# A change to a kernel

A Trainium2 kernel in raw Bass. Each change is traced through the code before it is run; then its result is given, and at the end why.

## The inputs

From the reference program:

~~~python
D_MODEL = 1024
BATCH = 1
SEQ = 512
DEPTH = 1
D_MIX = D_MODEL
D_REC = D_MIX // 2
D_ATT = D_MIX - D_REC
N_LRU_BLOCKS = 8
LRU_BLOCK = D_REC // N_LRU_BLOCKS
LRU_C = 8.0
CONV_WIDTH = 4
HEAD_DIM = 64
N_HEADS = D_ATT // HEAD_DIM
DILATED_PATTERNS = ((128, 1), (512, 4), (2048, 16))
ROPE_THETA = 10000.0
NORM_EPS = 1e-6
NEG_INF = -1e30
D_IN_PROJ = 2 * D_REC + 4 * D_ATT
SPLIT_IDX = (D_REC, 2 * D_REC, 2 * D_REC + D_ATT, 2 * D_REC + 2 * D_ATT, 2 * D_REC + 3 * D_ATT)
GRID_W = 64
CTX_LEN = 256
N_BRANCH = 3
BRANCH_WIDTH = D_MODEL // 2
POOL_WINDOWS = (2, 4, 8, 16)
POOL_GROUPS = len(POOL_WINDOWS)
POOL_GROUP_DIM = BRANCH_WIDTH // POOL_GROUPS
DIFF_HEAD_DIM = 64
DIFF_HEADS = BRANCH_WIDTH // (2 * DIFF_HEAD_DIM)
DIFF_V_DIM = 2 * DIFF_HEAD_DIM
DIFF_QK_WIDTH = DIFF_HEADS * 2 * DIFF_HEAD_DIM
DIFF_V_WIDTH = DIFF_HEADS * DIFF_V_DIM
ROPE_AXIS_FREQS = DIFF_HEAD_DIM // 4
Q_BLOCK = 128
RWKV_HEAD = 64
RWKV_HEADS = BRANCH_WIDTH // RWKV_HEAD
DECAY_LORA = 64
def setup_inputs(seed=0):
    out = dict(first_inputs(seed))
    for name, value in second_inputs(seed + 1).items():
        if name != "x":
            out[name + "_2"] = value
    return out
def setup_inputs(seed=0):
    import zlib
    import numpy as np
    out = dict(_drawn_inputs(seed))
    spreads = {}
    factors = {'conv_b': 3.531,
     'b_rg_a': 8.0,
     'b_rg_x': 8.0,
     'norm1_g_2': 4.24,
     'norm2_g_2': 3.234,
     'pool_scale_2': 3.405,
     'q_norm_g_2': 8.0,
     'k_norm_g_2': 8.0,
     'lambda_qk_2': 4.548,
     'subln_g_2': 27.596,
     'decay_w2_2': 6.55,
     'aaa_a0_2': 2.711,
     'aaa_a2_2': 3.628,
     'k_k_2': 22.417,
     'k_a_2': 3.399,
     'gn_w_2': 43.028,
     'gn_b_2': 64.0}
    for name, (base, spread) in spreads.items():
        noise = np.random.default_rng([zlib.crc32(name.encode()), seed]).standard_normal(out[name].shape)
        drawn = base * np.exp(spread * noise) if base else spread * noise
        out[name] = jnp.asarray(drawn.astype(out[name].dtype))
    for name, factor in factors.items():
        out[name] = (out[name] * factor).astype(out[name].dtype)
    return out
~~~

## The kernel

This version passes the check below. Parts that the changes do not touch are left out, as marked.

~~~python
import math
from contextlib import ExitStack
import numpy as np
import concourse.bass as bass
from concourse import mybir
F = mybir.dt.float32
I32 = mybir.dt.int32
U32 = mybir.dt.uint32
ALU = mybir.AluOpType
ACT = mybir.ActivationFunctionType
AX = mybir.AxisListType.X
D = 1024
S = 512
CTX = 256
NP = 16
NO = 8
# ... lines 17 to 21 left out
NCOL = 53100
# ... lines 23 to 62 left out
    def up(self, *name):
        self.n += 16
        self.at[name] = self.n
        return self.sem, 16
    def __getitem__(self, name):
        return self.sem, self.at.get(name if isinstance(name, tuple) else (name,), 0)
class Line:
# ... lines 70 to 74 left out
    def wait_ge(self, *tokens):
        for sem, value in tokens:
            if value > self.seen.get(id(sem), 0):
                self.seen[id(sem)] = value
                self.e.wait_ge(sem, value)
    def then_inc(self, *name):
        if not self.chain:
            self.ins.then_inc(self.sem, 1)
            self.n += 1
        assert self.dry or self.at[name] == self.n, name
        assert not self.dry or name not in self.at, name
        self.at[name] = self.n
        return self
    def mark(self, *name):
        self.at[name] = self.n
# ... lines 90 to 103 left out
    def dma(self, out, in_, signal, by_element=False):
        if by_element:
            self.e.dma_start(out, in_, allow_slow_non_contiguous=True).then_inc(*signal)
        else:
            self.e.dma_start(out, in_).then_inc(*signal)
    def gather(self, out, src, idx, signal):
        self.e.indirect_dma_start(out, None, src, bass.IndirectOffsetOnAxis(ap=idx, axis=0), bounds_check=S - 1, oob_is_err=False).then_inc(*signal)
# ... lines 111 to 113 left out
    def tt(self, out, a, b, op):
        self.begins()
        return self.ends(self.e.tensor_tensor(out, a, b, op))
    def ts(self, out, a, s1, s2, op0, op1=None):
        self.begins()
        if s2 is None:
            return self.ends(self.e.tensor_scalar(out, a, s1, None, op0))
        return self.ends(self.e.tensor_scalar(out, a, s1, s2, op0, op1))
# ... lines 122 to 130 left out
    def zero(self, out, value=0.0):
        self.begins()
        return self.ends(self.e.memset(out, value))
# ... lines 134 to 151 left out
    def act(self, out, a, func, **kw):
        self.begins()
        return self.ends(self.e.activation(out, a, func, **kw))
    def mm(self, out, lhs, rhs, start, stop):
        return self.ends(self.e.matmul(out, lhs, rhs, start=start, stop=stop))
    def tr(self, out, a, ident):
        return self.ends(self.e.transpose(out, a, ident))
# ... lines 159 to 194 left out
    def __init__(self, tile, n, top=0):
        self.t, self.n, self.top = tile, n, top
    def get(self, w, dt=None, **dims):
        a = self.t[:, self.top:self.top + w]
        self.top += w
        assert self.top <= self.n, (self.top, self.n)
        if dt is not None:
            a = a.bitcast(dt)
        if dims:
            names = " ".join(dims)
            a = a.rearrange(f"p ({names}) -> p {names}", **dims)
        return a
# ... lines 207 to 222 left out
class Stream:
    def __init__(self, bufs, counts, order):
        self.bufs, self.counts = bufs, counts
        self.slot = {c: n % len(bufs) for n, c in enumerate(order)}
        self.before = {c: order[n - len(bufs)] for n, c in enumerate(order) if n >= len(bufs)}
    def buf(self, c):
        return self.bufs[self.slot[c]]
    def count(self, c):
        return self.counts[self.slot[c]]
    def landed(self, c):
        return self.count(c)["w", c]
MAIN_CHUNKS = [0, 1, 2, 3, 6, 7, 8, 9, 10, 11, 4, 5, *range(14, 24), 12, 13, 24, 25, *range(26, 34), *range(40, 45)]
# ... lines 235 to 246 left out
def build(nc, T_):
# ... lines 248 to 255 left out
    fd = internal("fd", (S, D))
    out_rows = T_["out"].rearrange("o s d -> (o s) d")
    out_d = T_["out"].rearrange("o (t p) d -> p (o t) d", p=128)
    x_in = T_["x"].rearrange("o (t p) d -> p (o t) d", p=128)
    ctx_in = T_["ctx_2"].rearrange("o (t p) d -> p (o t) d", p=128)
    fdv = fd.rearrange("(t p) d -> p t d", p=128)
    ctx = ExitStack()
    with ctx:
        A_ = ctx.enter_context(nc.sbuf_tensor("arena", [128, NCOL], F))
        PSUM = ctx.enter_context(nc.psum_tensor("psum", [128, 8, 512], F))
        def sem(n):
            return ctx.enter_context(nc.semaphore(n))
        T, V, A, G, Y = Line(sem("s_pe"), False), Line(sem("s_dve"), True), Line(sem("s_act"), True), \
            Line(sem("s_pool"), True), Line(sem("s_sp"), False)
        ps = Psum(PSUM)
        counts = []
        def dma(name):
            counts.append(Count(sem("d_" + name)))
            return counts[-1]
        d_par, d_cst, d_x, d_bias, d_lnc, d_pos, d_wbd, d_na = [
            dma(n) for n in ("par", "cst", "x", "bias", "lnc", "pos", "wbd", "na")]
# ... lines 277 to 284 stand in the diff
        d_sp, d_kr, d_gw = [dma(f"sp{i}") for i in range(3)], [dma("kr0"), dma("kr1")], [dma(f"gw{i}") for i in range(3)]
        d_b4 = [dma("b40"), dma("b41")]
        d_gs, d_gl = dma("gs"), [dma(f"gl{i}") for i in range(8)]
        ar = Arena(A_, NCOL)
        wbufs = [ar.get(4096) for _ in range(3)]
        W = Stream(wbufs, [dma(f"w{i}") for i in range(3)], MAIN_CHUNKS)
        cst, par, eps = ar.get(NCONST), ar.get(NPARAM), ar.get(4)
        cs, lamc, iov, iovn = ar.get(256, k=8, v=32), ar.get(1), ar.get(16, I32), ar.get(1, I32)
        C = {n: cst[:, a:b] for n, (a, b) in CONSTS.items()}
        P = {n: par[:, a:b] for n, (a, b) in COLS.items()}
        ident, ones = C["ident"], C["ones"]
        mark0 = ar.top
        X, HT = ar.get(4096, t=4, d=1024), ar.get(4096, k=8, s=512)
        base = ar.top
        r0 = ar.get(4096)
        sg = r0[:, 0:24]
        bias = ar.get(14 * 128)
# ... lines 302 to 304 left out
        ht1 = [r0[:, 1024 * i:1024 * (i + 1)] for i in range(4)]
        XA, XC = ar.get(2064, m=4, s=516), ar.get(2048, m=4, s=512)
        dead = Arena(A_, 0, ar.top)
# ... lines 308 to 324 left out
        ar.top = base + 2048
        small = ar.get(64)
        mark2 = ar.top
# ... lines 328 to 342 left out
        ar.top = mark2
# ... lines 344 to 354 left out
        ar.top = mark4
# ... lines 356 to 364 left out
        class Rec:
            def __init__(self, d):
# ... lines 367 to 372 left out
                tt, ti, xb = g_(512, h=8, n=64), g_(512), g_(512)
# ... lines 374 to 392 left out
            def part(self, t, n, c):
                return (R[:, :, 128 * (c - 2):128 * (c - 1)], K[:, :, c4(c)], KK[:, :, c4(c)])[t] if n == 0 else self.own[t]
        c4 = lambda n: slice(128 * n, 128 * n + 128)
        recs = [Rec(d) for d in range(2)]
        GO, GP3 = ar.get(512), [ar.get(512, k=4, n=128) for _ in range(3)]
        b01_top = mark2 + 10240 + SMALL + 8192
        assert b01_top >= mark4
        ar.top = b01_top
        B01, MG = ar.get(4096, b=2, m=4, s=512), ar.get(4096, m=8, s=512)
        gt = [HT[:, i, :] for i in range(8)]
        early = W.buf(42)[:, 0:2048].rearrange("p (m s) -> p m s", m=4)
        br = [early, B01[:, 1], B2]
        ar.top = mark2 + 10240
# ... lines 406 to 413 left out
        grp, sm_, pg, dif, exd, g1_, g2_ = [ar.get(4) for _ in range(7)]
        gex = ar.get(16, t=4, e=4)
        OVi, OVx, cnt, ov, o1, onesr = [ar.get(32) for _ in range(6)]
        EID, EB = ar.get(16), ar.get(32)
        SUM = ar.get(160, t=5, e=32)
        TOK, IDX = ar.get(4, I32), ar.get(NB, I32)
        keep = ar.top
# ... lines 421 to 453 stand in the diff
        wk = lambda c: W.buf(c).rearrange("p (k n) -> p k n", k=8)
        wq = lambda c: W.buf(c).rearrange("p (k n) -> p k n", k=4)
        q4 = lambda b: b.rearrange("p (q s) -> p q s", q=4)
        def load(c):
            if c in W.before:
                Y.wait_ge(T["w", W.before[c]])
            Y.dma(W.buf(c), T_["w"][c], W.count(c).up("w", c))
# ... lines 461 to 464 left out
        def modulation_row(j):
            T.wait_ge(V["cs"], W.landed(j), *ps.take(ALL8, "mr", j))
            modulation_blocks(ps["mr", j], wk(j), range(8))
            T.then_inc("w", j)
        def modulation_columns(j):
            T.wait_ge(A["mr", j], d_cst["cst"], *ps.take(ALL8, "mc", j))
            T.tr(ps["mc", j][:, 0:128], mrow[j % 3], ident)
            T.then_inc("mc", j)
        def turn8(name, n, h, ring):
            for half in range(2):
                T.wait_ge(*ps.take(ring, name, n, half))
                b = ps[name, n, half]
                for q in range(4):
                    T.tr(b[:, c4(q)], h[:, c4(4 * half + q)], ident)
                T.then_inc(name, n, half)
        def turn8_act(name, n, dst, i):
            A.wait_ge(T[name, n, 0])
            A.act(dst[:, 0:4, c4(i)], q4(ps[name, n, 0]), ACT.Copy).then_inc(name, n, 0)
            ps.free(A.last(), name, n, 0)
        def turn8_dve(name, n, dst, i):
            V.wait_ge(T[name, n, 1])
            V.cp(dst[:, 4:8, c4(i)], q4(ps[name, n, 1])).then_inc(name, n, 1)
# ... lines 487 to 507 left out
        def pre_scalar():
            def row(j):
# ... lines 510 to 512 left out
                A.act(mrow[j % 3], ps["mr", j][:, 0:128], ACT.Copy).then_inc("mr", j)
# ... lines 514 to 522 left out
            A.act(small1[:, 12:16], small1[:, 0:4], ACT.Sqrt, bias=eps[:, 0:1], scale=1.0 / D).then_inc("sq1")
# ... lines 524 to 533 left out
        def pre_vector():
# ... lines 535 to 541 left out
            V.zero(eps[:, 2:3], value=0.0).then_inc("eps")
# ... lines 543 to 549 left out
            for i in range(4):
                V.ts(ht1[i], X[:, i, :], small1[:, 24 + i:25 + i], None, ALU.mult).then_inc("n1", i)
# ... lines 552 to 571 left out
        def proj1_tensor():
# ... lines 573 to 578 left out
            for t, (c, m) in enumerate(PROJ1):
                T.wait_ge(W.landed(c), *ps.take(ALL8, "p1", c, m))
# ... lines 581 to 592 left out
        def proj1_scalar():
# ... lines 594 to 598 left out
            for t, (c, m) in enumerate(PROJ1):
# ... lines 600 to 602 left out
                if c == 6:
                    A.act(XA[:, m, 4:516], b, ACT.Copy).then_inc("xa", m)
# ... lines 605 to 607 left out
                elif c == 10:
                    A.wait_ge(V["yan"])
                    A.act(VN[:, m, :], b, ACT.Copy).then_inc("v1", m)
# ... lines 611 to 663 left out
        def ada_tensor(j, q, ring):
            c = ada_chunk(j)
            if q == 0:
                T.wait_ge(W.landed(c), *ps.take(ring, "ada", j))
# ... lines 668 to 670 left out
        def ada_vector(j):
            V.wait_ge(T["w", ada_chunk(j)], d_bias["bias"])
# ... lines 673 to 676 left out
            V.tt(mrow[j % 3], ps["ada", j][:, 0:128], bias[:, c4(j - 4)], ALU.add).then_inc("ada", j)
# ... lines 678 to 707 left out
        def lru_scalar(t):
            m = t - 1
            if 0 <= m < 4:
# ... lines 711 to 717 left out
                A.act(s_, r_, ACT.Tanh, scale=lw[6][:, m:m + 1]).then_inc("th", m)
# ... lines 719 to 723 left out
            if t == 8:
                A.wait_ge(V["ya", 3])
                for m in range(4):
                    A.act(squares[m], XC[:, m, :], ACT.Square).then_inc("rsq", m)
            if t == 10:
                A.wait_ge(T["rs"])
                A.act(norm, ps["rs"], ACT.Sqrt, bias=eps[:, 0:1], scale=1.0 / 512).then_inc("rsr")
# ... lines 731 to 813 left out
        def att_scalar():
            for x in range(len(IT1) + 3):
# ... lines 816 to 824 left out
                if 0 <= x - 2 < len(IT1):
# ... lines 826 to 829 left out
                    A.act(PTb[(x - 2) % 2][:, 0:n], ps["pt1", x - 2][:, 0:n], ACT.Copy).then_inc("pt1", x - 2)
                    ps.free(A.last(), "pt1", x - 2)
                if 0 <= x - 3 < len(IT1) and IT1[x - 3][1] == 7:
# ... lines 833 to 835 left out
                    A.act(st1[:, 44 + i:45 + i], st1[:, 40 + i:41 + i], ACT.Sqrt, bias=eps[:, 0:1],
                          scale=1.0 / 512).then_inc("yr", i)
        def att_gated_vector(i):
            V.wait_ge(T["yt", i])
            V.cp(YBT[:, :, c4(i)], q4(ps["yt", i])).then_inc("ybt", i)
# ... lines 841 to 875 left out
        def out1_sync():
# ... lines 877 to 879 left out
            Y.wait_ge(T["pv1", 31], V["yb", 3], V["yan"], A["yr", 3], *mods_stored(9))
# ... lines 881 to 894 left out
        def out1_tensor():
            T.wait_ge(V["yan"])
            for i in range(4):
                if i == 1:
                    att_gated_tensor(3)
                for hf in range(2):
                    T.wait_ge(W.landed(12 + hf), V["ybt", i], *ps.take(ALL8, "mix", i, hf))
# ... lines 902 to 913 left out
            T.wait_ge(W.landed(26), A["f2", 2, 0], V["f2", 2, 1], *ps.take(ALL8, "p2", "pool", 0))
# ... lines 915 to 921 left out
        def out1_scalar():
            def rms(x, n):
                A.act(sq2, x, ACT.Square, accum_out=nst[:, n:n + 1])
                A.act(nst[:, 16 + n:17 + n], nst[:, n:n + 1], ACT.Sqrt, bias=eps[:, 0:1], scale=1.0 / D).then_inc("nst", n)
            A.wait_ge(T["pv1", 31], V["yb", 3])
            for i in range(4):
# ... lines 928 to 932 left out
                A.act(msb[i % 2][:, 0:512], ps["mix", i, 0], ACT.Copy).then_inc("mix", i)
# ... lines 934 to 943 left out
        def out1_vector():
# ... lines 945 to 954 left out
            for i in range(4):
# ... lines 956 to 966 left out
                V.tt(X[:, i, :], X[:, i, :], mx, ALU.add).then_inc("x1", i)
# ... lines 968 to 999 left out
        def proj2_tensor():
# ... lines 1001 to 1015 left out
            for n, m in TILES2:
                c = CHUNK2[n]
                if (n, m) != ("pool", 0):
                    T.wait_ge(W.landed(c), *ps.take(ALL8, "p2", n, m))
# ... lines 1020 to 1033 left out
        def proj2_scalar():
            def normed(n, m):
# ... lines 1036 to 1041 left out
                A.act(sq_of[n](m), ps["p2", n, m][:, 0:w], ACT.Square).then_inc("sq", n, m)
                yield
                A.wait_ge(T["bs", n, m])
                A.act(sq_of[n](m), ps["bs", n, m][:, 0:w], ACT.Sqrt, bias=eps[:, 0:1], scale=1.0 / 64).then_inc("rt", n, m)
# ... lines 1046 to 1048 left out
            for n, m in TILES2:
                if n == "pool":
                    A.wait_ge(T["p2", n, m], V["pz"])
                    A.act(PP[:, m, 8:520], ps["p2", n, m], ACT.Copy).then_inc("pool", m)
# ... lines 1053 to 1057 left out
                elif n == "v":
                    A.wait_ge(T["p2", n, m])
                    A.act(VD[:, m, :], ps["p2", n, m], ACT.Copy).then_inc("v2", m)
# ... lines 1061 to 1066 left out
        def proj2_vector():
            def pooled(m):
# ... lines 1069 to 1072 left out
                src, step, n, j = u, 1, 528, 0
                while step < w:
# ... lines 1075 to 1077 left out
                    src, n, step, j = dst, n2_, step * 2, j + 1
# ... lines 1079 to 1086 left out
            def normed(n, m):
                w, raw, sq = wide(n), raw_of[n](m), sq_of[n](m)
                yield
                V.wait_ge(A["rt", n, m])
# ... lines 1091 to 1104 left out
            V.zero(PP).then_inc("pz")
# ... lines 1106 to 1128 left out
        def diff_tensor():
# ... lines 1130 to 1134 left out
            def entry(fi, ks):
                if ks[0] == 0:
                    T.wait_ge(W.landed(30), *ps.take(FBANK, "p3", fi))
# ... lines 1138 to 1170 left out
        def diff_scalar():
            A.wait_ge(T["end2"], V["end2"], d_br["b0"])
            for x in range(NX + 4):
# ... lines 1174 to 1185 left out
                if 0 <= x - 2 < NX:
# ... lines 1187 to 1189 left out
                    A.act(AT[(x - 2) % 2], ps["pt2", x - 2][:, 0:768], ACT.Copy).then_inc("pt2", x - 2)
# ... lines 1191 to 1204 left out
                if 0 <= x - 4 < NX and IT2[x - 4][1] == 3:
# ... lines 1206 to 1209 left out
                    A.act(st2[:, 36:40], st2[:, 52:56], ACT.Sqrt, scale=1.0 / 128).then_inc("yd", i)
            A.mark("end3")
        def diff_vector():
            def out(i):
                V.wait_ge(T["tb", i])
                V.cp(B1[:, :, c4(i)], q4(ps["tb", i])).then_inc("b1", i)
                ps.free(V.last(), "tb", i)
            for x in range(NX + 5):
# ... lines 1218 to 1224 left out
                if 0 <= x - 1 < NX:
                    o, p = 4 * ((x - 1) % 2), Pm[(x - 1) % 3]
                    rc = st2[:, 16 + o:17 + o]
# ... lines 1228 to 1230 left out
                    V.stt(p[0], p[1], rc, p[0], ALU.mult, ALU.subtract).then_inc("mix2", x - 1)
# ... lines 1232 to 1253 left out
        def gate_load(i):
            n, m, h_ = i // 16, i // 2 % 8, i % 2
            if i > 2:
                Y.wait_ge(T["gw", i - 3])
            src = T_["w"][34 + 2 * n + m // 4, :, 1024 * (m % 4) + 512 * h_:1024 * (m % 4) + 512 * h_ + 512]
            Y.dma(GP3[i % 3].rearrange("p k n -> p (k n)"), src, d_gw[i % 3].up(i))
        def proj3_sync():
            for c in (30, 31, 32, 33):
                load(c)
            Y.wait_ge(*end3())
# ... lines 1264 to 1269 left out
        def proj3_tensor():
# ... lines 1271 to 1285 left out
            for c, m, fi in TILES3:
                T.wait_ge(W.landed(c))
# ... lines 1288 to 1307 left out
        def proj3_scalar():
# ... lines 1309 to 1317 left out
            def keys(m):
                A.wait_ge(V["kk0", m])
                A.act(kt[m % 2], KK[:, m, :], ACT.Square).then_inc("kq", m)
# ... lines 1321 to 1328 left out
            for c, m, fi in TILES3:
# ... lines 1330 to 1337 left out
                A.act(PR[fi % 2][:, 258:770], ps["p3", fi], ACT.Copy).then_inc("p3", fi)
# ... lines 1339 to 1441 left out
        def gate_scalar(j):
# ... lines 1443 to 1446 left out
            A.act(GO, ps["gt", n, m], ACT.Copy).then_inc("gt", n, m)
            ps.free(A.last(), "gt", n, m)
        half = lambda a, lv: a.rearrange("p h (b two m) -> p h b two m", two=2, m=1 << lv)
# ... lines 1450 to 1457 left out
        def rec_sync():
            for j in range(24):
# ... lines 1460 to 1462 left out
                Y.wait_ge(A["gt", *GJ[j]])
# ... lines 1464 to 1480 left out
        def finish_scalar(c, st, wait):
            yield
            A.wait_ge(V["fv", c])
            A.act(st[:, 16:24], st[:, 8:16], ACT.Sqrt, bias=eps[:, 1:2], scale=1.0 / 64).then_inc("fr", c)
# ... lines 1485 to 1487 left out
            A.act(B2[:, :, c4(c - 2)], q4(ps["ft", c]), ACT.Copy).then_inc("b2", c)
# ... lines 1489 to 1518 left out
        def rec_tensor(step, d, n, h_, fin):
# ... lines 1520 to 1567 left out
            elif step[0] == "u":
                lv = int(step[1])
                T.wait_ge(V["xb", d, n, lv], *ps.take(ring, "lu", d, n, lv))
# ... lines 1571 to 1643 left out
        def rec_scalar(step, d, n, h_, fin):
# ... lines 1645 to 1656 left out
            elif step == "p2":
# ... lines 1658 to 1668 left out
                A.act(B.DD[n % 3].rearrange("p m c -> p (m c)").unsqueeze(2), B.Lr[:, :, 64 * (1 - d):64 * (1 - d) + 1],
                      ACT.Copy).then_inc("e", d, n)
            elif step == "kn":
                for j in range(2):
# ... lines 1673 to 1677 left out
                    A.act(B.KNB[n % 2][:, j, :], ps["kn", d, n, j], ACT.Copy).then_inc("kn", d, n, j)
# ... lines 1679 to 1692 left out
            elif step == "y":
                if lat(d, n) and not second(n):
                    A.wait_ge(T["y", d, n])
                    A.act(YS[:, c - 2, :], ps["y", d, n], ACT.Copy).then_inc("y", c)
# ... lines 1697 to 1703 left out
        def rec_gpsimd():
            G.wait_ge(*end4())
            for d in range(2):
# ... lines 1707 to 1709 left out
                G.zero(recs[d].MP[0]).then_inc("z", d)
            for d in range(2):
                G.zero(recs[d].GB[1])
                G.zero(recs[d].GK[1]).then_inc("z1", d)
# ... lines 1714 to 1716 left out
            for n in range(1, 6):
                for d in range(2):
# ... lines 1719 to 1721 left out
                    for t in range(3):
                        if t or lat(d, n):
                            src, o = kd[t].rearrange("p (m s) -> p m s", m=4), 128 * c - (256 if t == 0 else 0)
# ... lines 1725 to 1730 left out
        def rec_vector(step, d, n, h_, fin):
# ... lines 1732 to 1790 left out
            elif step[0] == "x":
# ... lines 1792 to 1800 left out
                V.then_inc("xb", d, n, lv)
# ... lines 1802 to 1818 left out
            elif step == "a":
                if (n, h_) == (0, 0):
                    V.wait_ge(G["z", d])
                    V.zero(B.MP[0]).then_inc("mp", d, 0)
# ... lines 1823 to 1844 left out
        def merge_sync():
            def gate(j):
                Y.dma(gt[j % 8], gd[j], d_gl[j % 8].up(j))
            Y.wait_ge(*rend(0), d_gs["gs", 23])
            for j in range(8):
                gate(j)
            Y.wait_ge(*rend(1))
            Y.dma(B01[:, 1].rearrange("p m s -> p (m s)"), brd[1], d_re1.up("b1"))
            for j in range(8, 24):
                Y.wait_ge(V["mg", *GJ[j - 8]])
                gate(j)
                if j == 9:
                    Y.wait_ge(T["br", 0, 7])
# ... lines 1858 to 1862 left out
        def merge_gpsimd():
            G.wait_ge(T["lu", 0, 5, 5], V["tu", 0, 5])
            G.dma(early.rearrange("p m s -> p (m s)"), brd[0], d_re0.up("b0"))
            for c in (40, 41):
                if c == 41:
                    G.wait_ge(*rend(0), *rend(1))
                G.wait_ge(T["w", W.before[c]])
# ... lines 1870 to 1877 left out
        def merge_tensor(last):
            for n, m in GJ:
                cb = 40 + n
                T.wait_ge(d_b4[n]["w"] if n < 2 else W.landed(cb), *ps.take(BRBANK, "br", n, m))
                if m == 0:
                    T.wait_ge(*([d_re0["b0"]], [d_re1["b1"]], [A["b2", c] for c in (2, 3, 4, 5)])[n])
# ... lines 1884 to 1901 left out
        def merge_vector(last):
            V.wait_ge(*rend(0), *rend(1))
            for j, (n, m) in enumerate(GJ):
                if (n, m) == (2, 0):
# ... lines 1906 to 1911 left out
                    V.wait_ge(d_rt["tok"])
# ... lines 1913 to 1916 left out
                    V.tt(WG, WRT, bc(GC, 36), ALU.mult).then_inc("wg")
# ... lines 1918 to 1933 left out
        def route_tensor():
# ... lines 1935 to 1939 left out
            def out(i, hf, part):
                if part == 0:
                    T.wait_ge(W.landed(43 + hf), *ps.take(SIX, "ow", i, hf))
# ... lines 1943 to 1948 left out
            def turned(i, half):
                T.wait_ge(V["x2", i, half], *ps.take(SIX, "f4", i, half))
                for q in range(4):
                    T.tr(ps["f4", i, half][:, c4(q)], X[:, i, c4(4 * half + q)], ident)
                T.then_inc("f4", i, half)
            def logits(i, half):
                if half == 0:
                    T.wait_ge(*ps.take(SIX, "rt", i))
                T.wait_ge(A["f4", i, half])
                for k in range(4 * half, 4 * half + 4):
                    T.mm(ps["rt", i][:, 0:36], HT[:, k, c4(i)], WG[:, k, :], k == 0, k == 7)
                if half:
                    T.then_inc("rt", i)
# ... lines 1962 to 1994 left out
            T.mark("end5")
        def over_slots_tensor(p):
            if p in (0, 14):
                n, w, part = (("gate", NP, in_pair), ("gate2", NO, in_over))[p == 14]
                T.wait_ge(V[n], *ps.take(ALL8, n))
                for i in range(4):
                    for j in range(2):
                        T.mm(ps[n][:, 0:w], at_row(i, j), part(i, j), (i, j) == (0, 0), (i, j) == (3, 1))
# ... lines 2003 to 2007 left out
                        T.wait_ge(V["slot2", i, j])
                        T.mm(ps["slots2"][:, 0:NO], at_row(i, j), in_over(i, j), (i, j) == (0, 0), (i, j) == (3, 1))
                T.then_inc("slots2")
        def route_scalar():
            ss = small
            def turned(i, half):
                A.wait_ge(T["f4", i, half])
# ... lines 2015 to 2022 stand in the diff
                for j in range(2):
                    A.act(at_row(i, j), C["iota128"], ACT.Identity, scale=Q12[:, i, j:j + 1], bias=P12[:, i, j:j + 1])
                A.then_inc("ar", i)
            A.wait_ge(T["br36"])
            A.act(BR, ps["br36"][:, 0:36], ACT.Copy).then_inc("br36")
            ps.free(A.last(), "br36")
            for i in range(4):
                square(i, 0)
                if i:
                    rows(i - 1)
                turned(i, 0)
                square(i, 1)
                A.then_inc("sq", i)
                turned(i, 1)
# ... lines 2037 to 2043 stand in the diff
            A.wait_ge(V["dif"])
            A.act(exd, dif, ACT.Exp).then_inc("exd")
            A.mark("end5")
# ... lines 2047 to 2058 stand in the diff
            ss = small
            def out(i, hf):
                xs = X[:, i, hf * 512:(hf + 1) * 512]
                V.wait_ge(T["ow", i, hf])
                V.tt(tt_[hf], ps["ow", i, hf], rowA[:, hf * 512:(hf + 1) * 512], ALU.mult)
                ps.free(V.last(), "ow", i, hf)
                V.wait_ge(d_xb["x"])
                V.tt(xs, xs, tt_[hf], ALU.add).then_inc("x2", i, hf)
            def norm(i):
                V.wait_ge(A["sq", i])
                V.stt(ss[:, 8 + i:9 + i], ss[:, i:i + 1], EPS, ss[:, 4 + i:5 + i], ALU.add, ALU.add).then_inc("sm", i)
                V.wait_ge(A["ss", i])
                V.rec(ss[:, 16 + i:17 + i], ss[:, 12 + i:13 + i]).then_inc("rs", i)
            def group(i):
                V.wait_ge(T["rt", i], A["br36"])
                V.stt(GP[:, i, 0:4], ps["rt", i][:, 0:4], ss[:, 16 + i:17 + i], BR[:, 0:4], ALU.mult, ALU.add)
                V.stt(LG, ps["rt", i][:, 4:36], ss[:, 16 + i:17 + i], BR[:, 4:36], ALU.mult, ALU.add)
                ps.free(V.last(), "rt", i)
# ... lines 2077 to 2080 left out
                V.pred(LE[:, i, :], EQ[:, i, :].bitcast(U32), LG)
# ... lines 2082 to 2118 left out
            V.ts(IDX[:, 0:NP], ps["slots"][:, 0:NP], float(NOBODY), None, ALU.add).then_inc("idx")
# ... lines 2120 to 2141 left out
        def over_slots_vector():
# ... lines 2143 to 2180 left out
            for i in range(4):
                for j in range(2):
                    V.ts(at_row(i, j), C["iota128"], PT[:, i, j:j + 1], None, ALU.is_equal)
                    V.ts(in_over(i, j), C["iota32"][:, NP:NB], DF[:, i, j:j + 1], TOKF[:, i:i + 1], ALU.is_equal, ALU.mult)
# ... lines 2185 to 2189 left out
            V.ts(IDX[:, NP:NB], ps["slots2"][:, 0:NO], float(NOBODY), None, ALU.add)
# ... lines 2191 to 2193 left out
            V.mark("idx2")
            ps.free(V.last(), "slots2")
            for i in range(4):
                for j in range(2):
                    V.ts(in_over(i, j), C["iota32"][:, NP:NB], DF[:, i, j:j + 1], Gg[:, i, j:j + 1], ALU.is_equal, ALU.mult)
            V.mark("gate2")
            yield
            yield
# ... lines 2202 to 2210 stand in the diff
                        G.wait_ge(T["tn", p - 2, 1])
                    G.gather(XG[p % 2], fd, IDX[:, p:p + 1], d_xg[p % 2].up("xg", p))
                if p > 2:
                    G.wait_ge(V["yo", p - 3])
                    G.wait_ge(d_out["x", 3] if p == 3 else d_yo[p % 2]["yo", p - 4])
                    G.scatter_add(out_rows, IDX[:, p - 3:p - 2], YO[(p - 3) % 2], d_yo[(p - 3) % 2].up("yo", p - 3))
        def piece(p, q):
# ... lines 2218 to 2234 stand in the diff
        def expert_turn_tensor(T, ps, p, xg):
            T.wait_ge(xg)
            for half_ in range(2):
                T.wait_ge(*ps.take(ALL8, "tn", p, half_))
                for q in range(4):
                    T.tr(ps["tn", p, half_][:, c4(q)], XG[p % 2][:, c4(4 * half_ + q)], ident)
                T.then_inc("tn", p, half_)
        def expert_enter_tensor(T, V, A, ps, p, j, W_):
            w = [W_.buf((p, 2 * j + s)).rearrange("p (k n) -> p k n", k=8) for s in range(2)]
            T.wait_ge(W_.landed((p, 2 * j)), W_.landed((p, 2 * j + 1)), A["xt", p], V["xt", p], *ps.take(ALL8, "en", p, j))
# ... lines 2245 to 2270 stand in the diff
        def experts_tensor(T, V, A, ps, W_, xg, n, over_slots=lambda p: None):
            expert_turn_tensor(T, ps, 0, xg[0]["xg", 0])
            for p in range(n + 1):
                if p < n:
                    expert_enter_tensor(T, V, A, ps, p, 0, W_)
                if p >= 1:
                    expert_back_tensor(T, V, ps, p - 1)
                if p < n:
                    expert_enter_tensor(T, V, A, ps, p, 1, W_)
                if p + 1 < n:
                    expert_turn_tensor(T, ps, p + 1, xg[(p + 1) % 2]["xg", p + 1])
                over_slots(p)
                if p >= 1:
                    expert_leave_tensor(T, A, ps, p - 1, W_)
# ... lines 2285 to 2294 stand in the diff
            for p in range(n + 1):
                if p < n:
                    V.wait_ge(A["sg", p])
# ... lines 2298 to 2306 stand in the diff
                if p:
                    if p > 2:
                        V.wait_ge(yo[(p - 1) % 2]["yo", p - 3])
                    if n == NP and p == 1:
                        V.wait_ge(T["gate"])
                        V.cp(WTS[:, 0:NP], ps["gate"][:, 0:NP])
                        ps.free(V.last(), "gate")
                    V.wait_ge(d_rc["rowC"])
                    for hf in range(2):
                        V.wait_ge(T["dn", p - 1, hf])
                        cols = slice(512 * hf, 512 * hf + 512)
                        V.stt(YO[(p - 1) % 2][:, cols], ps["dn", p - 1, hf], WTS[:, first + p - 1:first + p], rowC[:, cols], ALU.mult, ALU.mult)
                        ps.free(V.last(), "dn", p - 1, hf)
                    V.mark("yo", p - 1)
                    next(over_slots, None)
# ... lines 2322 to 2331 stand in the diff
            for p in range(n + 1):
# ... lines 2333 to 2345 stand in the diff
        end6 = lambda: (T["end6"], V["end6"], A["end6"], G["end6"], d_yo[0]["yo", NP - 2], d_yo[1]["yo", NP - 1])
        oT, oV, oA, oG = Line(sem("o_pe"), False), Line(sem("o_dve"), True), Line(sem("o_act"), True), Line(sem("o_pool"), True)
        ops = Psum(PSUM)
        def over_load(r, p, q):
            if (p, q) in WO.before:
                Y.wait_ge(oT["we", WO.before[p, q]])
            src = T_["w"][0] if Y.dry else T_["w"][bass.ds(r * 3 + (45 + q // 2), 1)][0]
            Y.dma(WO.buf((p, q)), src, WO.count((p, q)).up("w", (p, q)))
        def over_sync(e):
            Y.wait_ge(*end6())
            for p in range(NO + 1):
                r = [None if Y.dry else e.value_load(iov[0:1, j:j + 1], min_val=0, max_val=31) for j in (p, p + NO) if p < NO]
# ... lines 2358 to 2363 left out
            Y.wait_ge(d_yoo[0]["yo", NO - 2], d_yoo[1]["yo", NO - 1])
        def over_gpsimd(e):
            G.wait_ge(*end6())
            for p in range(NO + 3):
                if p < NO:
                    if p > 1:
                        G.wait_ge(oT["tn", p - 2, 1])
                    G.gather(XG[p % 2], fd, IDX[:, NP + p:NP + p + 1], d_xgo[p % 2].up("xg", p))
# ... lines 2372 to 2390 left out
        def tail_sync():
            Y.wait_ge(*end6())
# ... lines 2393 to 2494 left out
        def sync_program(e):
# ... lines 2496 to 2507 left out
            else:
                seen = dict(Y.seen)
                Y.wait_ge(V["iov"])
# ... lines 2511 to 2604 left out
def mask_constants():
# ... lines 2606 to 2610 left out
    for d in range(2):
# ... lines 2612 to 2618 left out
        before = (t < s) if d == 0 else (t > s)
# ... lines 2620 to 2672 left out
~~~

## The check

Each version is built for the chip and then run in the instruction-level simulator with its race detector on. The run must end, and the outputs must be finite and agree with the reference within bounds. A version can fail by a data race, a semaphore race, a deadlock, NaN or inf, wrong values, a read of memory that it has not written, or a refusal by the build. The simulator fills memory that was never written with NaN and refuses most reads of bytes that still belong to an earlier tile.

## Change 1, to the kernel above

~~~diff
--- before.py
+++ after.py
@@ -277,8 +277,10 @@
         d_mod = [dma(f"mod{i}") for i in range(3)]
         d_g1, d_n1, d_n3, d_tb, d_xd, d_br, d_rw, d_gn = [
             dma(n) for n in ("g1", "n1", "n3", "tb", "xd", "br", "rw", "gn")]
-        d_xb, d_re0, d_re1, d_rt, d_fd, d_rc, d_out = [
-            dma(n) for n in ("xb", "re0", "re1", "rt", "fd", "rc", "out")]
+        d_xb, d_re0, d_re1, d_rt, d_rc, d_out = [
+            dma(n) for n in ("xb", "re0", "re1", "rt", "rc", "out")]
+        d_fd = [dma("fd0"), dma("fd1")]
+        d_wp = [dma("wp0"), dma("wp1")]
         d_wh = [[dma(f"wh{n}{i}") for i in range(2)] for n in range(2)]
         d_xg, d_yo = [dma("xg0"), dma("xg1")], [dma("yo0"), dma("yo1")]
         d_xgo, d_yoo = [dma("xgo0"), dma("xgo1")], [dma("yoo0"), dma("yoo1")]
@@ -421,33 +423,33 @@
         assert keep == mark2 + 10240 + SMALL, keep - mark2 - 10240
         ROWS = r0[:, 1024:2048]
         mod2 = Arena(A_, base + 1024, base)
-        WG, GC, SHC, BR, LG = mod2.get(288, k=8, e=36), mod2.get(8), mod2.get(8), mod2.get(36), mod2.get(32)
-        ar.top = mark2 + 2048
-        ht3 = [ar.get(1024) for _ in range(4)]
+        WG, BR, LG = mod2.get(288, k=8, e=36), mod2.get(36), mod2.get(32)
+        EB10 = A_[:, mark2:mark2 + 4096]
+        ar.top = mark2 + 4096
+        ht3 = [ar.get(1024) for _ in range(2)]
         tt_ = [ar.get(512) for _ in range(2)]
         ar.top = mark2 + 8192
         YO = [ar.get(1024) for _ in range(2)]
         rowA = YO[0]
-        SHB = ht3[3].rearrange("p (k n) -> p k n", k=8)
+        SHB = ht3[1].rearrange("p (k n) -> p k n", k=8)
         ar.top = keep
         rest = [ar.get(4096) for _ in range(2)]
         assert ar.top == b01_top
         ar.top += 4096
         rest += [ar.get(4096), HT.rearrange("p k s -> p (k s)")]
-        WRT = ar.get(288, k=8, e=36)
-        ar.top = mark2
-        XG = [ar.get(1024) for _ in range(2)]
-        XT = [ar.get(1024, k=8, s=128) for _ in range(2)]
-        SGm, AC = [ar.get(512) for _ in range(2)], [ar.get(512) for _ in range(2)]
-        ACT_T = [ar.get(512, k=4, s=128) for _ in range(2)]
+        tail = ar.get(528)
+        WRT, ACT_T = tail[:, 0:288].rearrange("p (k e) -> p k e", k=8), tail[:, 0:512].rearrange("p (k s) -> p k s", k=4)
+        GC, SHC = tail[:, 512:520], tail[:, 520:528]
+        XG, SGm = ht3, tt_
+        XT = r0[:, 0:1024].rearrange("p (k s) -> p k s", k=8)
+        ar.top = mark2 + 7168
         rowC = ar.get(1024)
-        assert ar.top <= mark2 + 8192
         j0 = len(MAIN_CHUNKS) % 3
-        ebufs = [*rest[0:2], wbufs[j0], B01.rearrange("p b m s -> p (b m s)"), wbufs[(j0 + 1) % 3], wbufs[(j0 + 2) % 3],
+        ebufs = [*rest[0:2], wbufs[j0], B01.rearrange("p b m s -> p (b m s)"), EB10, wbufs[(j0 + 1) % 3], wbufs[(j0 + 2) % 3],
                  rest[2], rest[3], X.rearrange("p t d -> p (t d)")]
         def used(n):
             return [c for p in range(n + 1) for c in [(p, q) for q in range(4 if p < n else 0)] + [(p - 1, q) for q in (4, 5) if p]]
-        WE = Stream(ebufs, [dma(f"we{i}") for i in range(9)], used(NP))
+        WE = Stream(ebufs, [dma(f"we{i}") for i in range(10)], used(NP))
         WO = Stream(ebufs[0:6], [dma(f"wo{i}") for i in range(6)], used(NO))
         hl = lambda k: HT[:, k, :]
         hc = lambda k: HCT[:, k, :]
@@ -2015,8 +2017,10 @@
                 A.act(HT[:, 4 * half:4 * half + 4, c4(i)], q4(ps["f4", i, half]), ACT.Copy).then_inc("f4", i, half)
                 ps.free(A.last(), "f4", i, half)
             def square(i, hf):
+                if i > 1:
+                    A.wait_ge(d_fd[i % 2][i - 2])
                 A.wait_ge(V["x2", i, hf])
-                A.act(ht3[i][:, 512 * hf:512 * hf + 512], X[:, i, 512 * hf:512 * hf + 512], ACT.Square, scale=1.0 / 32,
+                A.act(ht3[i % 2][:, 512 * hf:512 * hf + 512], X[:, i, 512 * hf:512 * hf + 512], ACT.Square, scale=1.0 / 32,
                       accum_out=ss[:, 4 * hf + i:4 * hf + i + 1])
             def rows(i):
                 A.wait_ge(V["sb", i])
@@ -2037,7 +2041,7 @@
                 A.wait_ge(V["sm", i])
                 A.act(ss[:, 12 + i:13 + i], ss[:, 8 + i:9 + i], ACT.Sqrt).then_inc("ss", i)
                 A.wait_ge(V["rs", i])
-                A.act(ht3[i], X[:, i, :], ACT.Copy, scale=ss[:, 16 + i:17 + i]).then_inc("h3", i)
+                A.act(ht3[i % 2], X[:, i, :], ACT.Copy, scale=ss[:, 16 + i:17 + i]).then_inc("h3", i)
             rows(3)
             A.wait_ge(V["gex"])
             A.act(gex, gex, ACT.Exp).then_inc("gex")
@@ -2047,12 +2051,9 @@
         def route_gpsimd():
             G.wait_ge(T["ow", 0, 0], V["mg", 2, 7])
             G.dma(rowC, mods2[0, 5120:6144].partition_broadcast(128), d_rc.up("rowC"))
-            for b in XG:
-                G.zero(b)
-            G.mark("xg")
             for i in range(4):
                 G.wait_ge(A["h3", i])
-                G.dma(fdv[:, i, :], ht3[i], d_fd.up(i))
+                G.dma(fdv[:, i, :], ht3[i % 2], d_fd[i % 2].up(i))
                 G.wait_ge(V["x2", i, 1])
                 G.dma(out_d[:, i, :], X[:, i, :], d_out.up("x", i))
         def route_vector():
@@ -2202,9 +2203,9 @@
             V.wait_ge(T["gate2"])
             V.cp(WTS[:, NP:NB], ps["gate2"][:, 0:NO])
             ps.free(V.last(), "gate2")
-        end5 = lambda: (T["end5"], V["end5"], A["end5"], d_fd[3])
+        end5 = lambda: (T["end5"], V["end5"], A["end5"], d_fd[0][2], d_fd[1][3])
         def experts_gpsimd():
-            G.wait_ge(V["idx"], d_fd[3], G["xg"])
+            G.wait_ge(V["idx"], d_fd[0][2], d_fd[1][3])
             for p in range(NP + 3):
                 if p < NP:
                     if p > 1:
@@ -2218,17 +2219,29 @@
             return 45 + 3 * (p + NP * (q % 2)) + q // 2
         def experts_sync():
             ended = (T["br0"], V["br0"], A["br0"], d_rt["tok"])
-            free = [ended, ended, (T["w", MAIN_CHUNKS[-3]],), (T["w", 41],), (T["w", MAIN_CHUNKS[-2]],), (T["w", MAIN_CHUNKS[-1]],),
+            free = [ended, ended, (T["w", MAIN_CHUNKS[-3]],), (T["w", 41],), (T["w", 42],), (T["w", MAIN_CHUNKS[-2]],), (T["w", MAIN_CHUNKS[-1]],),
                     (T["ow", 3, 1],), (T["rt", 3],), (T["f4", 3, 1], A["h3", 3], d_out["x", 3], d_xg[0]["xg", 0])]
             half_of = lambda a, hf: a.rearrange("p (k n) -> p k n", k=4)[:, :, 512 * hf:512 * hf + 512]
             def halves(p):
                 for hf in range(2):
+                    if hf and p == NP - 1:
+                        for part in range(2):
+                            for q in (4, 5):
+                                b, src = [half_of(a, hf)[:, 2 * part:2 * part + 2] for a in (WE.buf((p, q)), T_["w"][piece(p, q)])]
+                                Y.dma(b, src, WE.count((p, q)).up("w", (p, q)) if part else d_wp[q - 4].up("part"))
+                        continue
                     for q in (4, 5):
                         b, src = WE.buf((p, q)), T_["w"][piece(p, q)]
                         Y.dma(half_of(b, hf), half_of(src, hf), WE.count((p, q)).up("w", (p, q)) if hf else d_wh[p % 2][q - 4].up("half"))
             for n, (p, q) in enumerate(used(NP)):
-                Y.wait_ge(*(free[n] if n < 9 else (T["we", WE.before[p, q]],)))
-                if p < NP - 2 or q < 4:
+                if WE.before.get((p, q)) == (0, 0):
+                    Y.wait_ge(T["enh"])
+                    for c in used(NP)[n:n + 2]:
+                        Y.dma(WE.buf(c)[:, 0:2048], T_["w"][piece(*c)][:, 0:2048], WE.count(c).up("w0", c))
+                Y.wait_ge(*(free[n] if n < 10 else (T["we", WE.before[p, q]],)))
+                if WE.before.get((p, q)) in ((0, 0), (0, 1)):
+                    Y.dma(WE.buf((p, q))[:, 2048:4096], T_["w"][piece(p, q)][:, 2048:4096], WE.count((p, q)).up("w", (p, q)))
+                elif p < NP - 2 or q < 4:
                     Y.dma(WE.buf((p, q)), T_["w"][piece(p, q)], WE.count((p, q)).up("w", (p, q)))
                 elif q == 5:
                     halves(p)
@@ -2245,26 +2258,31 @@
             for k in range(8):
                 for s in range(2):
                     r = slice(64 * s, 64 * s + 64)
-                    T.mm(ps["en", p, j][r, :], XT[p % 2][:, k, r], w[s][:, k, :], k == 0, k == 7)
+                    T.mm(ps["en", p, j][r, :], XT[:, k, r], w[s][:, k, :], k == 0, k == 7)
+                if W_ is WE and (p, j, k) == (0, 0, 3):
+                    T.then_inc("enh")
             T.then_inc("en", p, j)
             for q in (2 * j, 2 * j + 1):
                 T.mark("we", (p, q))
         def expert_back_tensor(T, V, ps, p):
             T.wait_ge(V["ac", p], *ps.take(ALL8, "eb", p))
             for q in range(4):
-                T.tr(ps["eb", p][:, c4(q)], AC[p % 2][:, c4(q)], ident)
+                T.tr(ps["eb", p][:, c4(q)], SGm[p % 2][:, c4(q)], ident)
             T.then_inc("eb", p)
         def expert_leave_tensor(T, A, ps, p, W_):
             w = [W_.buf((p, 4 + s)).rearrange("p (k n) -> p k n", k=4) for s in range(2)]
             parted = W_ is WE and p >= NP - 2
             T.wait_ge(A["act", p])
             for hf in range(2):
-                T.wait_ge(*[d_wh[p % 2][q - 4]["half"] if parted and hf == 0 else W_.landed((p, q)) for q in (4, 5)])
+                last = parted and p == NP - 1 and hf == 1
+                T.wait_ge(*[d_wp[q - 4]["part"] if last else d_wh[p % 2][q - 4]["half"] if parted and hf == 0 else W_.landed((p, q)) for q in (4, 5)])
                 T.wait_ge(*ps.take(ALL8, "dn", p, hf))
                 for k in range(4):
+                    if last and k == 2:
+                        T.wait_ge(*[W_.landed((p, q)) for q in (4, 5)])
                     for s in range(2):
                         r = slice(64 * s, 64 * s + 64)
-                        T.mm(ps["dn", p, hf][r, :], ACT_T[p % 2][:, k, r], w[s][:, k, hf * 512:(hf + 1) * 512], k == 0, k == 3)
+                        T.mm(ps["dn", p, hf][r, :], ACT_T[:, k, r], w[s][:, k, hf * 512:(hf + 1) * 512], k == 0, k == 3)
                 T.then_inc("dn", p, hf)
             for q in (4, 5):
                 T.mark("we", (p, q))
@@ -2285,10 +2303,10 @@
         def experts_vector(T, V, A, ps, n, first, yo, over_slots=iter(())):
             def turn(p):
                 V.wait_ge(T["tn", p, 1])
-                if p > 1:
-                    V.wait_ge(T["en", p - 2, 1])
+                if p > 0:
+                    V.wait_ge(T["en", p - 1, 1])
                 for k in range(4, 8):
-                    V.ts(XT[p % 2][:, k, :], ps["tn", p, 1][:, c4(k - 4)], GC[:, k:k + 1], SHC[:, k:k + 1], ALU.mult, ALU.add)
+                    V.ts(XT[:, k, :], ps["tn", p, 1][:, c4(k - 4)], GC[:, k:k + 1], SHC[:, k:k + 1], ALU.mult, ALU.add)
                 V.then_inc("xt", p)
                 ps.free(V.last(), "tn", p, 1)
             turn(0)
@@ -2298,9 +2316,7 @@
                     V.tt(SGm[p % 2], SGm[p % 2], ps["en", p, 0], ALU.mult)
                     ps.free(V.last(), "en", p, 0)
                     V.wait_ge(T["en", p, 1])
-                    if p > 1:
-                        V.wait_ge(T["eb", p - 2])
-                    V.tt(AC[p % 2], SGm[p % 2], ps["en", p, 1], ALU.mult).then_inc("ac", p)
+                    V.tt(SGm[p % 2], SGm[p % 2], ps["en", p, 1], ALU.mult).then_inc("ac", p)
                     ps.free(V.last(), "en", p, 1)
                 if p + 1 < n:
                     turn(p + 1)
@@ -2322,10 +2338,10 @@
         def experts_scalar(T, V, A, ps, n):
             def turn(p):
                 A.wait_ge(T["tn", p, 0])
-                if p > 1:
-                    A.wait_ge(T["en", p - 2, 1])
+                if p > 0:
+                    A.wait_ge(T["en", p - 1, 1])
                 for k in range(4):
-                    A.act(XT[p % 2][:, k, :], ps["tn", p, 0][:, c4(k)], ACT.Identity, scale=GC[:, k:k + 1], bias=SHC[:, k:k + 1])
+                    A.act(XT[:, k, :], ps["tn", p, 0][:, c4(k)], ACT.Identity, scale=GC[:, k:k + 1], bias=SHC[:, k:k + 1])
                 A.then_inc("xt", p)
                 ps.free(A.last(), "tn", p, 0)
             turn(0)
@@ -2333,13 +2349,13 @@
                 if p < n:
                     A.wait_ge(T["en", p, 0])
                     if p > 1:
-                        A.wait_ge(V["ac", p - 2])
+                        A.wait_ge(T["eb", p - 2])
                     A.act(SGm[p % 2], ps["en", p, 0], ACT.Sigmoid).then_inc("sg", p)
                 if p >= 1:
                     A.wait_ge(T["eb", p - 1])
-                    if p > 2:
-                        A.wait_ge(T["dn", p - 3, 1])
-                    A.act(ACT_T[(p - 1) % 2], q4(ps["eb", p - 1]), ACT.Copy).then_inc("act", p - 1)
+                    if p > 1:
+                        A.wait_ge(T["dn", p - 2, 1])
+                    A.act(ACT_T, q4(ps["eb", p - 1]), ACT.Copy).then_inc("act", p - 1)
                     ps.free(A.last(), "eb", p - 1)
                 if p + 1 < n:
                     turn(p + 1)
~~~

### Trace

1. The diff in order.
- Semaphores: `d_fd` becomes two counts; `d_wp` is new (two); WE gets ten counts instead of nine.
- Layout: WG, BR and LG stay in the first 1024 columns of `r0`. GC and SHC move to `tail[512:528]`. EB10 is mark2+0..4096, `ht3` shrinks to two buffers, and XG aliases `ht3`. SGm aliases `tt_`, XT is `r0[0:1024]`, ACT_T is `tail[0:512]`, and AC is gone.
- Route: `square` waits on `d_fd`; `h3` and the fd DMA use `ht3[i % 2]`; the zeroing of XG and `G["xg"]` go.
- experts_sync: tenth free entry, the part split of the last piece, and an early first half for two reloads after `enh`.
- Tensor, vector, scalar: single XT and ACT_T, product in place in SGm, waits shifted.

2. Addresses relative to mark2. EB10 0..4096; ht3[0] 4096..5120; ht3[1] 5120..6144; tt_ 6144..7168; rowC 7168..8192; YO 8192..10240. Nothing overlaps. Formerly rowC followed XG 2048, XT 2048, SGm 1024, AC 1024 and ACT_T 1024, so it also began at 7168. SHB was ht3[3] = 2048+3072 = 5120, the same bytes as now.

3. Does the tail still fit? The part after `rest[2]` grows from 288 to 528 columns. NCONST, NPARAM and SMALL are not printed, so the total cannot be formed. The known pieces are 12288+278+8192+2112+10240+8192+8192+528 = 50022, which leaves 3078 of 53100 for those three. This remains a small residual risk.

4. SHB is now overwritten at i=1 instead of i=3. Could A overwrite it before `br36` has read it? route_scalar runs `A.wait_ge(T["br36"])` before the first `square`, so SHB has been used by then.

5. ht3 rotation. i=0,1: no wait. i=2: waits `d_fd[0][0]` = 16. i=3: waits `d_fd[1][1]` = 16. The fd DMA for i=2 is issued only after `A["h3", 2]`, which follows A's wait for 16, so no second increment can help meet that wait. G needs h3 0 and x2 (0,1) to reach the next DMA, both earlier than square(2), so there is no cycle. The final values are `d_fd[0][2]` = 32 and `d_fd[1][3]` = 32, covering all four stores.

6. XG without zeroing. Gather 0 writes ht3[0], whose last reader is fd store 2; gather 1 writes ht3[1], last read by store 3. G waits for both at 32. An index outside bounds leaves its row alone. Would that row be unwritten? No: both buffers were filled completely by `A.act(ht3[i % 2], X[:, i, :], ...)`. The rows hold finite normalised tokens, and the same out-of-bounds index is handed to the scatter. The printed uses of `G["xg"]` are gone too.

7. EB10's first load is n=4, chunk (1,0), after `T["w", 42]`. In MAIN_CHUNKS the last five are 40..44, so [-3] is 42 and wbufs[j0] already waits on the same value. B2 is read by branch 2 with chunk 42; its placement is not printed, but T has finished with it at that mark. Whether merge_vector keeps scratch below mark2+4096 is in left-out lines. The former XG zeroing waited for `V["mg", 2, 7]`, but that wait also precedes the rowC DMA, so it does not prove such scratch.

8. The ten-slot list. ebufs is rest0, rest1, wbufs[j0], B01, EB10, wbufs[j0+1], wbufs[j0+2], rest2, HT, X; `free` is ended, ended, w42, w41, w42, w43, w44, ow 3 1, rt 3, then the X tuple. These match slot by slot. used(16) begins (0,0..3), (1,0..3), (0,4), (0,5), (2,0), (2,1). X takes (0,5); its wait on xg 0 needs no weight.

9. Early halves. At n=10 `before` of (2,0) is (0,0), and of (2,1) is (0,1). Y waits `enh`, then writes columns 0:2048 of rest0 and rest1. With k=8, n=512 those are k=0..3. `enh` is attached after k=3, s=1, so both buffers' first four slices are finished; the Trainium skill's TensorE page says MATMULs start and complete in program order. Columns 2048:4096 follow after `we` of (0,0) and (0,1). The count goes 16, 32, 48, and T waits for 48, needing both DMAs although they share the semaphore. The earlier wait for 16 precedes `enh`, so it cannot be met by them. The increment `enh` sits on its own matmul, distinct from the one for `en`.

10. Last piece p=15. hf=0 uses `d_wh[1]`. For hf=1, part 0 brings k 0,1 on `d_wp`, part 1 brings k 2,3 on the slot count. T waits `part` = 16 before k=0 and `landed` before k=2. For p=14 `last` is false and the old path holds.

11. Single XT. Its bytes cover WG, BR and LG. turn(0) on A follows tn 0, which follows gather 0, which follows `V["idx"]`, after V's logits. WG's matmuls are earlier on T. In-flight trips: turn(1) waits en 0,1; turn(15) waits en 14,1. T issues enter(p,1) before turn(p+1), so the new wait closes no cycle. GC and SHC at tail 512..528 miss ACT_T; their writer is not printed.

12. In-place SGm. V multiplies by en p,0, then en p,1, then T transposes it. A reuses the slot for p after `T["eb", p - 2]`, the last reader; eb p-2 is issued in trip p-1, before enter(p,0). For p=0, tt_ was last touched by V before xt 0, and en 0,0 waits for that.

13. Single ACT_T. act p-1 waits `T["dn", p - 2, 1]`, issued at the end of T's trip p-1. At trip 1 it lands on WRT, which was used for WG before routing. Middle trip p=8: A waits eb 6, writes sg 8, waits eb 7 and dn 6, writes act 7, then turn(9) waits tn 9 and en 8,1. T's order en 8,0; eb 7; en 8,1; tn 9; dn 7 supplies each in time. At p=16, act 15 waits dn 14, issued in trip 15. The over phase starts after end6 and uses the same rules on its own counters; WO's six buffers now include EB10, free by then.

14. Weighing. No printed line shows a fault. The riskiest new access is the weight DMA into EB10, closed for B2 by `(T["w", 42],)`; unseen scratch there and the arena total are the leftovers. The version is expected to pass.

Verdict before the run: it passes the check (chance of passing: 80 in 100).

### Result

The version passed the check. It also gave the right result on a Trainium2 chip.

## Why change 1 passed

A near version failed with a semaphore race:

~~~text
SemaphoreRace: PE (I-9615) waits for semaphore $134 d_wh10 >= 16, which can be met by SP (I-17260) (incremented it to 16) and also by SP (I-17262) (incremented it to 32): on hardware the wait may pass after either.
~~~

From that version to this one:

~~~diff
--- before.py
+++ after.py
@@ -281,4 +281,5 @@
             dma(n) for n in ("xb", "re0", "re1", "rt", "rc", "out")]
         d_fd = [dma("fd0"), dma("fd1")]
+        d_wp = [dma("wp0"), dma("wp1")]
         d_wh = [[dma(f"wh{n}{i}") for i in range(2)] for n in range(2)]
         d_xg, d_yo = [dma("xg0"), dma("xg1")], [dma("yo0"), dma("yo1")]
@@ -2228,5 +2229,5 @@
                             for q in (4, 5):
                                 b, src = [half_of(a, hf)[:, 2 * part:2 * part + 2] for a in (WE.buf((p, q)), T_["w"][piece(p, q)])]
-                                Y.dma(b, src, WE.count((p, q)).up("w", (p, q)) if part else d_wh[p % 2][q - 4].up("part"))
+                                Y.dma(b, src, WE.count((p, q)).up("w", (p, q)) if part else d_wp[q - 4].up("part"))
                         continue
                     for q in (4, 5):
@@ -2275,5 +2276,5 @@
             for hf in range(2):
                 last = parted and p == NP - 1 and hf == 1
-                T.wait_ge(*[d_wh[p % 2][q - 4]["part" if last else "half"] if last or parted and hf == 0 else W_.landed((p, q)) for q in (4, 5)])
+                T.wait_ge(*[d_wp[q - 4]["part"] if last else d_wh[p % 2][q - 4]["half"] if parted and hf == 0 else W_.landed((p, q)) for q in (4, 5)])
                 T.wait_ge(*ps.take(ALL8, "dn", p, hf))
                 for k in range(4):
~~~

The easiest place to break was the split load of the last expert piece. For p = 15, `halves` issues the `half` DMAs and then the `part` DMAs with nothing making Y wait between them. Three groups are thus in flight, and T must tell them apart.

The line that keeps this right is `WE.count((p, q)).up("w", (p, q)) if part else d_wp[q - 4].up("part")`, paired with `d_wp[q - 4]["part"] if last`. `half` alone raises `d_wh[1]` to 16, the first part alone raises `d_wp` to 16, and the rest goes to the slot's own count.

In the near version `part` also went to `d_wh[p % 2][q - 4]`. For p = 15 and q = 4 that is `d_wh10`, counted 16 by `half` and 32 by `part`. T's wait for 16, before the hf = 0 matmuls, could be met by either: the message names SP I-17260 to 16 and SP I-17262 to 32.

The rule comes from the message. The Trainium skill's DMA page gives the hardware reason: transfers sharing a semaphore can fill each other's count, so each in-flight slot needs its own.

The slot count is also raised twice, by `w0` and `w`, on the reloads of (0,0) and (0,1). That is safe: T's wait for 16 lies before `enh`, and its next wait is for 48, which needs both.

The trace in hindsight. Step 10 decided it: it gave `half`, `part` and the slot count their own waits, though it did not ask what a shared counter would do. Step 9 did ask that for the `w0` and `w` pair and closed it with the order around `enh`. The passing build and run settle step 3's arena total (50022 known columns, 3078 left for the three unprinted sizes), and showed no conflict in this run over step 7's unseen scratch under EB10. Steps 3, 7 and 11 leaned on left-out lines: the sizes, B2's placement with the scratch, and the writer of GC and SHC.

To carry over. When a DMA is split into pieces awaited separately, check that no other piece that may be in flight can raise the count an earlier wait looks for. Either each piece has its own semaphore, or the later piece's increment is ordered after the earlier wait or after the increments that this wait counts.
